# A change to a kernel

A Trainium2 kernel in raw Bass. Each change is traced through the code before it is run; then its result is given, and at the end why.

## The inputs

From the reference program:

~~~python
D_MODEL = 1024
BATCH = 1
SEQ = 1024
DEPTH = 2
GRID_W = 64
CTX_LEN = 256
D_MIX = 2 * D_MODEL
SSD_HEADS = 16
SSD_HEAD_DIM = 64
SSD_WIDTH = SSD_HEADS * SSD_HEAD_DIM
SSD_GROUPS = 4
SSD_HPG = SSD_HEADS // SSD_GROUPS
SSD_STATE = 128
SSD_GN = SSD_GROUPS * SSD_STATE
SSD_XBC = SSD_WIDTH + 2 * SSD_GN
SSD_DT = 2 * SSD_HEADS
SSD_CHUNK = 128
SHORT_CONV = 3
DIFF_HEADS = 4
DIFF_DIM = 64
DIFF_WIDTH = DIFF_HEADS * 2 * DIFF_DIM
DIFF_SCALE = DIFF_DIM ** -0.5
Q_BLOCK = 128
ROPE_BASE = 10000.0
ROPE_FREQS = DIFF_DIM // 4
HY_WIDTH = D_MIX - SSD_WIDTH - DIFF_WIDTH
HY_ORDER = 2
HY_BANDS = 16
HY_EMB = 1 + 2 * HY_BANDS
HY_HIDDEN = 64
HY_DECAY_FAST = 0.3
HY_DECAY_SLOW = 1.5
HY_DECAY_TARGET = 1e-2
HY_MIN_DECAY = math.log(HY_DECAY_TARGET) / HY_DECAY_SLOW
HY_MAX_DECAY = math.log(HY_DECAY_TARGET) / HY_DECAY_FAST
IN_SIZES = (SSD_WIDTH, SSD_XBC, SSD_DT, DIFF_WIDTH, DIFF_WIDTH, DIFF_WIDTH, DIFF_WIDTH, 3 * HY_WIDTH, HY_WIDTH)
N_IN = sum(IN_SIZES)
~~~

The reference program's inputs, by name, type and shape:

~~~text
x: float32 [1, 1024, 1024]
c: float32 [1, 1024]
ctx: float32 [1, 256, 1024]
c_ctx: float32 [1024]
w_ada: float32 [2, 1024, 3072]
b_ada: float32 [2, 3072]
w_in: float32 [2, 1024, 7200]
ssd_conv_w: float32 [2, 3, 2048]
ssd_conv_b: float32 [2, 2048]
ssd_dt_bias: float32 [2, 2, 16]
ssd_a_log: float32 [2, 2, 16]
ssd_d: float32 [2, 16]
ssd_norm_w: float32 [2, 1024]
diff_lambda: float32 [2, 4, 64]
hy_conv_w: float32 [2, 3, 1536]
hy_conv_b: float32 [2, 1536]
hy_w1: float32 [2, 33, 64]
hy_b1: float32 [2, 64]
hy_w2: float32 [2, 64, 64]
hy_b2: float32 [2, 64]
hy_w3: float32 [2, 64, 2048]
hy_b3: float32 [2, 2048]
hy_freq: float32 [2, 64]
hy_bias: float32 [2, 2, 512]
w_out: float32 [2, 2048, 1024]
ln_g: float32 [2, 1024]
ln_b: float32 [2, 1024]
~~~

## The kernel

This version passes the check below. Parts that the changes do not touch are left out, as marked.

~~~python
import math
from contextlib import ExitStack, contextmanager
import numpy as np
import concourse.bass as bass
from concourse import mybir
F32 = mybir.dt.float32
F32R = mybir.dt.float32r
ACT = mybir.ActivationFunctionType
ALU = mybir.AluOpType
AX = mybir.AxisListType
P = 128
D = 1024
KD = D // P
LAT, CTX = 1024, 256
T = CTX + LAT
TT = T // P
CT = CTX // P
DEPTH = 2
GRID_W = 64
HEADS, HD = 16, 64
GROUPS, HPG, NS = 4, 4, 128
AH, AD = 4, 64
HYW = 512
# ... lines 24 to 26 left out
KM = D_MIX // P
# ... lines 28 to 31 left out
BANK = 512
GW = 512
SIN_RANGE = 1.5 * 2.0 ** 23
Z0, XBC0, DT0, Q0, K0, V0, GD0, HP0, GH0, N_IN = 0, 1024, 3072, 3104, 3616, 4128, 4640, 5152, 6688, 7200
def lam_init(layer):
    return 0.8 - 0.6 * math.exp(-0.3 * layer)
def rope_tables():
# ... lines 39 to 41 left out
    row, col = tok // GRID_W, tok % GRID_W
# ... lines 43 to 110 left out
def stage(nc, *names):
    with ExitStack() as ctx:
        sems = [ctx.enter_context(nc.semaphore(n)) for n in names]
        yield ctx, sems
        nums = sorted(s.num for s in sems)
        starts = [n for n in nums if n - 1 not in nums]
        for first in starts:
            last = first
            while last + 1 in nums:
                last += 1
            nc.all_engine_barrier(sems_to_clear=range(first, last + 1))
def sb(nc, ctx, name, shape, dtype=F32):
    return ctx.enter_context(nc.sbuf_tensor(name, list(shape), dtype))
def ps(nc, ctx, name, cols):
    return ctx.enter_context(nc.psum_tensor(name, [P, cols], F32))
# ... lines 126 to 128 left out
def norm_stage(nc, tag, u_hi, u_lo, ident, src_lat, src_ctx, c, c_ctx, w_ada, b_ada, mod_dram):
# ... lines 130 to 132 left out
    with stage(nc, tag + "c_in", tag + "wada_first", tag + "wada0", tag + "wada1", tag + "wada2", tag + "bada", tag + "cond_ready",
               tag + "mod_mm", tag + "mod_ready", tag + "modT_mm", tag + "modT_ready",
               tag + "h_in0", tag + "h_in1", tag + "h_in2", tag + "var_ready", tag + "std_ready", tag + "rstd_ready", tag + "xn_ready",
               tag + "xT_ready", tag + "hi_ready", tag + "u_act", tag + "u_dve", tag + "lo_ready", tag + "dve_step", tag + "stored") as (ctx, sems):
        (c_in, wada_first, wada0, wada1, wada2, bada, cond_ready, mod_mm, mod_ready, modT_mm, modT_ready, h_in0, h_in1, h_in2, var_ready,
         std_ready, rstd_ready, xn_ready, xT_ready, hi_ready, u_act, u_dve, lo_ready, dve_step, stored) = sems
# ... lines 139 to 163 left out
        with nc.Block() as block:
# ... lines 165 to 196 left out
            def _(act):
                def turned(n):
# ... lines 199 to 201 left out
                    act.activation(u_hi[:, k, cols(b)], x_of(n), ACT.Identity, scale=scale, bias=shift).then_inc(hi_ready, 1)
# ... lines 203 to 218 left out
            def _(pool):
                for b, tiles in enumerate(batches):
                    pool.wait_ge(rstd_ready, b + 1)
                    for t in tiles:
                        pool.tensor_scalar(xn[:, t], xn[:, t], mv[:, 0, t:t + 1], mv[:, 3, t:t + 1], ALU.subtract, ALU.mult).then_inc(xn_ready, 1)
            @block.vector
            def _(dve):
                step = 0
                def statistics(b):
                    nonlocal step
                    dve.wait_ge(h_in[b], 16)
                    for t in batches[b]:
                        for i in range(2):
                            dve.bn_stats(st[:, t, i], xn[:, t, i * BANK:(i + 1) * BANK]).then_inc(dve_step, 1)
                    for i, t in enumerate(batches[b]):
                        dve.wait_ge(dve_step, step + 2 * (i + 1))
                        dve.bn_aggr(mv[:, 0:2, t], st[:, t]).then_inc(dve_step, 1)
                    step += 3 * len(batches[b])
                    ts = slice(batches[b][0], batches[b][-1] + 1)
                    dve.wait_ge(dve_step, step)
# ... lines 239 to 245 left out
                def remainders(b):
                    for n in range(KD * b, KD * (b + 1)):
# ... lines 248 to 255 left out
                        dve.tensor_tensor(u_lo[:, k, cols(b)], u[:, n % 4, 0:width(b)], u_hi[:, k, cols(b)], ALU.subtract).then_inc(lo_ready, 1)
# ... lines 257 to 264 left out
                dve.tensor_copy(modT[:].rearrange("p a b -> p (a b)"), pT[:, 0:4 * KD]).then_inc(modT_ready, 1)
# ... lines 266 to 349 left out
def weave(tiles, n_rope, chunks, pieces):
# ... lines 351 to 380 left out
    for m, (on_pe, on_dve, on_act) in enumerate(tiles):
        for p in range(POINTS):
            now += on_pe / POINTS
            if m < n_rope:
                continue
# ... lines 386 to 397 left out
        clock["DVE"] = max(clock["DVE"], clock["ACT"]) + on_dve if on_dve else clock["DVE"]
        clock["ACT"] = max(clock["ACT"], clock["DVE"] if on_dve else 0.0) + on_act
        clock["POOL"] = max(clock["POOL"], now) + 4.6
    for e in ("DVE", "ACT", "POOL", "SP"):
# ... lines 402 to 408 stand in the diff
    for kind, col, n, t0, dst, crow in runs:
        for i in range(n):
            tiles.append((kind, col + P * i, t0, dst, i, crow, shaped, silus, SCALE if col == Q0 else 1.0))
            shaped += kind not in ("gate", "keep")
# ... lines 413 to 417 left out
    chunks = [(J, o, q, tok) for J, tok, fwd_d, kf_d in filters for q in range(HYW // CW) for o in range(ORDER)]
    NCH = len(chunks)
    turns_before = [sum(c[0] // 2 for c in chunks[:i]) for i in range(NCH + 1)]
    f0 = min(tok for J, tok, fwd_d, kf_d in filters)
# ... lines 422 to 424 left out
    with stage(nc, tag + "w0_in", tag + "w1_in", tag + "tables_in", tag + "w_rounded", tag + "w_split", tag + "pad_ready", tag + "acc_ready", tag + "acc_free",
               tag + "swapped0", tag + "swapped1", tag + "conv_step", tag + "finished", tag + "silu_done", tag + "ctx_copied", tag + "qk_rounded", tag + "qk_split",
               tag + "stored0", tag + "stored1", tag + "mlp_in", tag + "w3_in", tag + "mat_in", tag + "dec_in", tag + "bias_in", tag + "mlp_mm", tag + "mlp_step", tag + "sin_done",
               tag + "w_step", tag + "e_mm", tag + "e_ready", tag + "fixed", tag + "squared", tag + "sq_added", tag + "norm_mm", tag + "norm_step", tag + "dft_step", tag + "r_ready",
               tag + "k_mm", tag + "k_read", tag + "skip_added", tag + "k_step", tag + "k_stored") as (ctx, sems):
        (w0_in, w1_in, tables_in, w_rounded, w_split, pad_ready, acc_ready, acc_free, swapped0, swapped1, conv_step, finished, silu_done, ctx_copied, qk_rounded, qk_split,
# ... lines 431 to 439 stand in the diff
        zero = sb(nc, ctx, tag + "zero", [P, 1])
        taps = sb(nc, ctx, tag + "taps", [P, 4, n_taps])
        late = sb(nc, ctx, tag + "late", [P, 2 * T + 2 * LAT], F32R)
        parts = late[:, 0:2 * T].rearrange("p (a t) -> p a t", a=2)
# ... lines 444 to 448 left out
        w3eo = sb(nc, ctx, tag + "w3eo", [HID + 1, 2, ORDER, HYW])
# ... lines 450 to 470 left out
        with nc.Block() as block:
            @block.sync
            def _(sp):
                def filter_load(kind, a):
                    if kind == "MAT":
                        J, tok, fwd_d, kf_d = filters[a]
# ... lines 477 to 480 left out
                        else:
                            sp.wait_ge(k_mm, turns_before[ORDER * HYW // CW])
                        sp.dma_start(mats[:, 0:4 * J + 2], fwd_d).then_inc(mat_in, 16)
                    elif kind == "DEC":
# ... lines 485 to 487 left out
                        sp.dma_start(dec[:, 0:J], decay_d[:, tok // P:tok // P + J, q * CW:(q + 1) * CW]).then_inc(dec_in, 16)
                    elif kind == "BI":
                        J, o, q, tok = chunks[a]
                        sp.wait_ge(r_ready, a + 1)
                        sp.dma_start(skip, bias_d[o, q * CW:(q + 1) * CW].partition_broadcast(P)).then_inc(bias_in, 16)
                    else:
                        J, o, q, tok = chunks[a]
                        kf_d = filters[a // (ORDER * HYW // CW)][3]
                        sp.wait_ge(k_step, 3 * (a + 1))
                        cols = slice(q * CW, (q + 1) * CW)
                        for s in range(J // 2):
                            sp.dma_start(kf_d[o][:, 4 * s:4 * s + 4, cols], K[:, s]).then_inc(k_stored, 16)
                        sp.dma_start(kf_d[o][:, 2 * J, cols], K_last).then_inc(k_stored, 16)
# ... lines 501 to 509 stand in the diff
                        with nc.allow_non_contiguous_dma(reason="conv taps onto the partitions"):
                            at = 0
                            for weights, bias in convs:
# ... lines 513 to 517 left out
                        sp.dma_start(feat, feat_d).then_inc(mlp_in, 16)
                        sp.dma_start(w1, w1_d).then_inc(mlp_in, 16)
                        sp.dma_start(w2, w2_d).then_inc(mlp_in, 16)
                        for j, v in enumerate((b1_d, b2_d, freq_d)):
                            sp.dma_start(vec[:, j:j + 1], v.rearrange("(p a) -> p a", a=1)).then_inc(mlp_in, 16)
                        sp.dma_start(w3[0:HID].rearrange("p a o n -> p (a o n)"), w3_d).then_inc(w3_in, 16)
                        sp.dma_start(w3[HID:HID + 1].rearrange("p a o n -> p (a o n)"), b3_d.rearrange("(a n) -> a n", a=1)).then_inc(w3_in, 16)
# ... lines 525 to 528 left out
            def _(pool):
# ... lines 530 to 541 left out
                        for half in range(2):
                            pool.wait_ge(sq_added, 2 * x + half)
                            pool.tensor_tensor(sum_sq, sum_sq, sq[:, half * 2 * CW:(half + 1) * 2 * CW], ALU.add).then_inc(sq_added, 1)
                pool.wait_ge(pad_ready, 1)
# ... lines 546 to 556 stand in the diff
            @block.tensor
            def _(pe):
                def bank_free(lay, i):
                    return lay * NP + i - 1 if i >= 2 else 1 + max(j for j in range(i, NP, 2))
# ... lines 561 to 585 left out
                def norm(c):
# ... lines 587 to 591 left out
                    for e in range(2):
                        mm = pe.matmul(S1[:, 0:CW], tri[:, 2], sum_sq[:, e * CW:(e + 1) * CW], start=(e == 0), stop=(e == 1))
# ... lines 594 to 614 left out
                def filter_mm(kind, a, b):
                    if kind == "M":
                        mlp(a, b)
                    elif kind == "E":
                        filter_rows(a, b)
                    elif kind == "N":
                        norm(a)
# ... lines 622 to 629 stand in the diff
                            for c, w in halves(0, T - t0):
                                a = (m % 2) * 3 * BANK + c
                                mm = pe.matmul(acc[:, a:a + w], (w_hi, w_lo)[wp][:, m % 2, k], (u_hi, u_lo)[up][:, k, t0 + c:t0 + c + w],
                                               start=(k == n == 0), stop=(k == KD - 1 and n == 2))
                        if k == KD - 1:
                            mm.then_inc(acc_ready, 1)
                        if (k + 1) % (KD // POINTS) == 0:
                            for item, x, y in slots["PE"][m][k // (KD // POINTS)]:
# ... lines 638 to 641 left out
            def _(act):
# ... lines 643 to 671 left out
                for m, (kind, col, t0, dst, i, crow, shaped, silus, gain) in enumerate(tiles):
# ... lines 673 to 675 left out
                    act.wait_ge(acc_ready, m + 1)
# ... lines 677 to 683 left out
                    else:
                        if kind == "rope" and t0 == 0:
                            act.activation(fin[:, s, 0:CTX], acc[:, a:a + CTX], ACT.Copy, scale=gain).then_inc(ctx_copied, 1)
                            ctx_copies += 1
                        elif t0 == 0:
                            act.activation(stg[:, 1:1 + CTX], acc[:, a:a + CTX], ACT.Copy).then_inc(ctx_copied, 1)
                            ctx_copies += 1
                        act.activation(stg[:, STG_LAT:STG_LAT + LAT], acc[:, a + CTX - t0:a + T - t0], ACT.Copy, scale=gain).then_inc(acc_free, 1)
# ... lines 692 to 696 left out
                        if kind == "rope":
# ... lines 698 to 701 left out
                            act.activation(parts[:, 0, t0:T], fin[:, s, t0:T], ACT.Copy).then_inc(qk_rounded, 1)
# ... lines 703 to 714 left out
            def _(dve):
                do = Steps(dve, dft_step)
                levels = {}
                def reduce_angle(lay, i):
# ... lines 719 to 727 left out
                    dve.tensor_scalar(b, b, SIN_RANGE, None, ALU.subtract).then_inc(mlp_step, 1)
# ... lines 729 to 734 left out
                def even_odd_weights():
                    dve.wait_ge(w3_in, 32)
                    dve.tensor_tensor(w3eo[:, 0], w3[:, 0], w3[:, 1], ALU.add).then_inc(w_step, 1)
                    dve.tensor_tensor(w3eo[:, 1], w3[:, 0], w3[:, 1], ALU.subtract).then_inc(w_step, 1)
# ... lines 739 to 808 left out
                dve.wait_ge(tables_in, 64 * len(convs) + 32)
                steps = 0
                for m, (kind, col, t0, dst, i, crow, shaped, silus, gain) in enumerate(tiles):
# ... lines 812 to 814 left out
                    if kind in ("gate", "keep"):
                        continue
                    dve.wait_ge(acc_free, m + 1)
                    if kind == "rope":
# ... lines 819 to 825 left out
                        dve.tensor_tensor(parts[:, 1, t0:T], fin[:, s, t0:T], parts[:, 0, t0:T], ALU.subtract).then_inc(qk_split, 1)
                        continue
# ... lines 828 to 835 left out
                    dve.scalar_tensor_tensor(fin[:, s, CTX:T], stg[:, STG_LAT + 1:STG_LAT + 1 + LAT], taps[:, 2, tile:tile + 1], cv[:, CTX + 1:], ALU.mult, ALU.add).then_inc(conv_step if kind == "conv_gated" else finished, 1)
                    if kind == "conv_gated":
                        steps += 1
                        dve.wait_ge(conv_step, steps)
# ... lines 840 to 857 stand in the diff
        tmp = sb(nc, ctx, tag + "tmp", [P, 4, TT * H2])
        dts = sb(nc, ctx, tag + "dts", [P, TT, H2])
# ... lines 860 to 866 stand in the diff
        pl = ps(nc, ctx, tag + "pl", 2 * BANK)
        pt = ps(nc, ctx, tag + "pt", 3 * BANK)
        N = TT * H2
        flat = "p t h -> p (t h)"
        lam = pl[:, 0:N].rearrange("p (t h) -> p t h", h=H2)
        end = pl[:, BANK:BANK + N].rearrange("p (t h) -> p t h", h=H2)
        with nc.Block() as block:
            @block.sync
            def _(sp):
                with nc.allow_non_contiguous_dma(reason="128 columns of w_in"):
                    sp.dma_start(wdt[:], w_in[:, DT0:DT0 + P].rearrange("(k p) n -> p k n", p=P)).then_inc(wdt_in, 16)
# ... lines 878 to 884 stand in the diff
            def _(pe):
                pe.wait_ge(wdt_split, 2)
                for k in range(KD):
                    for n, (up, wp) in enumerate(PASSES):
                        for c, w in halves(0, T):
                            mm = pe.matmul(pt[:, c:c + w], wdt_s[wp][:, k], u[up][:, k, c:c + w], start=(k == n == 0), stop=(k == KD - 1 and n == 2))
                mm.then_inc(dt_mm, 1)
                for t in range(TT):
                    if t == 1:
                        pe.wait_ge(dt_copied, 1)
# ... lines 895 to 900 stand in the diff
                        if t == 0:
                            pe.wait_ge(wv_split, k + 1)
                        for n, (up, wp) in enumerate(PASSES):
# ... lines 904 to 918 stand in the diff
                for k in range(0, KD):
# ... lines 920 to 925 stand in the diff
                act.activation(alog[:], alog[:], ACT.Exp).then_inc(act_step, 1)
                act.wait_ge(dve_step, 2)
                act.activation(tmp[:, 1], tmp[:, 1], ACT.Exp, scale=-1.0).then_inc(act_step, 1)
                act.wait_ge(act_step, 2)
                act.activation(tmp[:, 1], tmp[:, 1], ACT.Ln, bias=1.0).then_inc(act_step, 1)
                act.wait_ge(ldt_step, 1)
# ... lines 932 to 945 stand in the diff
                    return v[:].unsqueeze(1).to_broadcast([P, TT, H2])
                x3 = tmp[:, 0].rearrange("p (t h) -> p t h", h=H2)
                dve.wait_ge(wdt_in, 16)
                dve.tensor_copy(wdt_s[0][:], wdt[:]).then_inc(wdt_split, 1)
                dve.wait_ge(wdt_split, 1)
                dve.tensor_tensor(wdt_s[1][:], wdt[:], wdt_s[0][:], ALU.subtract).then_inc(wdt_split, 1)
                dve.wait_ge(dt_mm, 1)
                dve.tensor_copy(dtT[:], pt[0:H2, 0:T]).then_inc(dt_copied, 1)
                dve.wait_ge(dtT_mm, 1)
                dve.wait_ge(vec_in, 32)
                dve.tensor_tensor(x3, pd[:, 0:N].rearrange("p (t h) -> p t h", h=H2), bc(bias), ALU.add).then_inc(dve_step, 1)
                dve.wait_ge(dve_step, 1)
                dve.scalar_tensor_tensor(tmp[:, 1], tmp[:, 0], -1.0, tmp[:, 0], ALU.mult, ALU.max).then_inc(dve_step, 1)
                dve.tensor_scalar(tmp[:, 2], tmp[:, 0], 0.0, None, ALU.max).then_inc(dve_step, 1)
                dve.wait_ge(act_step, 3)
                dve.wait_ge(dve_step, 3)
                dve.tensor_tensor(dt.rearrange(flat), tmp[:, 1], tmp[:, 2], ALU.add).then_inc(dve_step, 1)
                dve.wait_ge(dve_step, 4)
                dve.tensor_tensor(x3, dt, bc(alog), ALU.mult).then_inc(dve_step, 1)
                dve.wait_ge(dve_step, 5)
                dve.tensor_scalar(tmp[:, 3], tmp[:, 0], -1.0, None, ALU.mult).then_inc(dve_step, 2)
                dve.tensor_scalar(ldt[:].rearrange(flat), dt.rearrange(flat), 1e-37, None, ALU.max).then_inc(ldt_step, 1)
                dve.wait_ge(la_mm, 1)
                dve.tensor_copy(la, lam).then_inc(la_ready, 1)
                dve.wait_ge(la_ready, 1)
                dve.wait_ge(ldt_step, 2)
# ... lines 972 to 982 stand in the diff
C1, C3 = math.cos(math.pi / 8), math.cos(3 * math.pi / 8)
class Steps:
    def __init__(self, engine, sem):
        self.engine, self.sem, self.n = engine, sem, 0
# ... lines 987 to 989 left out
    def sub(self, out, a, b):
        self.engine.tensor_tensor(out, a, b, ALU.subtract).then_inc(self.sem, 1)
# ... lines 992 to 1140 left out
def attention_hyena_stage(nc, tag, layer, first_tile, ident, lam_vecs, qk_d, v_d, gate_d, hp_d, kf_d, fwd_d, inv_d, o_d):
# ... lines 1142 to 1159 left out
    before = [sum(batches[:n]) for n in range(NU + 1)]
    with stage(nc, tag + "lam_in", tag + "s00_in", tag + "s01_in", tag + "s10_in", tag + "s11_in", tag + "v0_in", tag + "v1_in",
# ... lines 1162 to 1166 left out
               tag + "q_mm", tag + "q_copied", tag + "z_step", tag + "out_ready", tag + "hy_stored") as (ctx, sems):
        (lam_in, s00_in, s01_in, s10_in, s11_in, v0_in, v1_in, lam_step, lam_exp, scored, maxed, exped, mix_step, mixed, turned, turned_copied,
         pv_done, squared, log_done, rms_ready, scaled, o_turned, gated, stored0, stored1) = sems[:25]
        u_in, x_in, k_in = sems[25:29], sems[29:33], sems[33:35]
        (kn_in, mats_in, rows_turned, rows_copied, dft_step, r_ready, x_mm, prod_step, y_ready, q_mm, q_copied, z_step, out_ready, hy_stored) = sems[35:]
# ... lines 1172 to 1192 left out
        lam = sb(nc, ctx, tag + "lam", [P, 4])
# ... lines 1194 to 1200 left out
        pt = sb(nc, ctx, tag + "pt", [P, 2, 2, P])
# ... lines 1202 to 1211 left out
        with nc.Block() as block:
            @block.sync
            def _(sp):
                def load(h):
# ... lines 1216 to 1218 left out
                    for m in range(2):
                        lo = row + AD * m
                        for part in range(2):
                            at = slice(AD * part, AD * (part + 1))
                            sp.dma_start(q_s[at, s, m, t0:].bitcast(F32), qk_d[part, lo:lo + AD, t0:]).then_inc(score_in[s][m], 16)
                            sp.dma_start(k_hi[at, s, m].bitcast(F32), qk_d[0, HYW + lo:HYW + lo + AD]).then_inc(score_in[s][m], 16)
                            sp.dma_start(k_lo[at, s, m].bitcast(F32), qk_d[1, HYW + lo:HYW + lo + AD]).then_inc(score_in[s][m], 16)
                    sp.dma_start(v_s[:, s], v_d.rearrange("(t p) n -> p t n", p=P)[:, :, row:row + P]).then_inc(value_in[s], 16)
# ... lines 1227 to 1277 left out
            def _(pe):
# ... lines 1279 to 1307 left out
                def turn_out(n):
                    pe.wait_ge(scaled, n + 1)
                    pe.transpose(pT[:, 2 * P:3 * P], o_t[:, n % 2], ident[:, :]).then_inc(o_turned, 1)
# ... lines 1311 to 1855 left out
def hyena_stage(nc, tag, J, tok0, ident, hp_d, kf_d, fwd_d, inv_d, o_d):
# ... lines 1857 to 1859 left out
    with stage(nc, tag + "v_in", tag + "x1_in", tag + "x2_in", tag + "mats_in", tag + "k0_in", tag + "k1_in", tag + "turned", tag + "tok_ready",
# ... lines 1861 to 1879 left out
        with nc.Block() as block:
            @block.sync
            def _(sp):
                sp.dma_start(xg[:], rows(0)).then_inc(v_in, 16)
                sp.dma_start(x1T, rows(HYW)).then_inc(x1_in, 16)
# ... lines 1885 to 1888 left out
                sp.dma_start(xg[:], rows(2 * HYW)).then_inc(x2_in, 16)
# ... lines 1890 to 1947 left out
            def _(act):
                for i in range(2 * J):
                    act.wait_ge(turned, i + 1)
                    dst = u[:, :, i] if i < J else x1[:, :, i - J]
                    act.activation(dst, pX[:, (i % 2) * BANK:(i % 2) * BANK + HYW].rearrange("p (h n) -> p h n", h=2), ACT.Copy).then_inc(tok_ready, 1)
                for i, (o, h, k) in enumerate(turns):
                    act.wait_ge(q_mm, i + 1)
                    act.activation(R[:, h, k].rearrange("p a n -> p (a n)"), pQ[:, (i % 4) * BANK:(i % 4 + 1) * BANK], ACT.Copy).then_inc(q_ready, 1)
            @block.vector
            def _(dve):
# ... lines 1958 to 1963 left out
                def products(o, h):
                    dve.wait_ge(k_in[o], 16)
                    for k in range(J):
# ... lines 1967 to 1981 left out
                        dve.tensor_tensor(R[:, h, k, 0], t[:, 0], t[:, 3], ALU.subtract).then_inc(prod_step, 1)
# ... lines 1983 to 2007 left out
def output_stage(nc, tag, first_tile, tri, o_d, w_out, norm_w, mod_d, ln_g, ln_b, h_lat, h_ctx, dst_lat, dst_ctx):
    tiles = list(range(first_tile, TT))
    NT = len(tiles)
    with stage(nc, tag + "w0_in", tag + "w1_in", tag + "w2_in", tag + "nw_in", tag + "vec_in", tag + "o_in", tag + "h_in", tag + "w_rounded", tag + "w_split", tag + "o_rounded", tag + "o_split", tag + "squared",
               tag + "sq_mm", tag + "out_mm", tag + "ms_ready", tag + "rms_ready", tag + "a_read", tag + "b_read", tag + "h_read", tag + "step",
               tag + "var_ready", tag + "std_ready", tag + "done", tag + "stored0", tag + "stored1") as (ctx, sems):
        (w0_in, w1_in, w2_in, nw_in, vec_in, o_in, h_in, w_rounded, w_split, o_rounded, o_split, squared, sq_mm, out_mm, ms_ready, rms_ready, a_read, b_read, h_read, step,
         var_ready, std_ready, done, stored0, stored1) = sems
        stored = (stored0, stored1)
        w_in = (w0_in, w1_in, w2_in)
        WS = len(w_in)
        w_hi = sb(nc, ctx, tag + "w_hi", [P, KM, D], F32R)
        w_lo = sb(nc, ctx, tag + "w_lo", [P, KM, D], F32R)
# ... lines 2021 to 2034 left out
        with nc.Block() as block:
            @block.sync
            def _(sp):
# ... lines 2038 to 2046 left out
                for k in range(KM):
                    if k >= WS:
                        sp.wait_ge(w_split, k - WS + 1)
                    sp.dma_start(rows[:, k % WS], w_out[k * P:(k + 1) * P]).then_inc(w_in[k % WS], 16)
                    if k == 0:
                        load_o(0)
                for i in range(2):
                    sp.dma_start(gate[:, i], mod_d[i].partition_broadcast(P)).then_inc(vec_in, 16)
                sp.dma_start(gb[:, 0], ln_g.partition_broadcast(P)).then_inc(vec_in, 16)
                sp.dma_start(gb[:, 1], ln_b.partition_broadcast(P)).then_inc(vec_in, 16)
                for i in range(NT):
# ... lines 2058 to 2061 left out
                    else:
                        sp.wait_ge(w_split, KM)
                    load_h(i)
            @block.tensor
            def _(pe):
                for i in range(NT):
# ... lines 2068 to 2077 left out
                    for acc, first, last in ((pA, 0, SSD_TILES), (pB, SSD_TILES, KM)):
                        if first and i:
                            pe.wait_ge(b_read, i)
                        for k in range(first, last):
                            if i == 0:
                                pe.wait_ge(w_split, k + 1)
# ... lines 2084 to 2089 left out
            def _(act):
# ... lines 2091 to 2098 left out
                def square(i):
# ... lines 2100 to 2105 left out
                    act.activation(o_hi[:, i % 2], oT[:], ACT.Copy).then_inc(o_rounded, 1)
                act.wait_ge(nw_in, 16)
                for k in range(KM):
                    act.wait_ge(w_in[k % WS], 16 * (k // WS + 1))
                    act.activation(w_hi[:, k], rows[:, k % WS], ACT.Copy, scale=nw[:, k:k + 1] if k < SSD_TILES else 1.0).then_inc(w_rounded, 1)
# ... lines 2111 to 2122 left out
            def _(dve):
                def split(i):
                    dve.wait_ge(squared, i + 1)
                    dve.wait_ge(o_rounded, i + 1)
                    dve.tensor_tensor(o_lo[:, i % 2], oT[:], o_hi[:, i % 2], ALU.subtract).then_inc(o_split, 1)
                dve.wait_ge(nw_in, 16)
                for k in range(KM):
                    dve.wait_ge(w_rounded, k + 1)
                    raw = rows[:, k % WS]
                    if k < SSD_TILES:
                        dve.scalar_tensor_tensor(w_lo[:, k], raw, nw[:, k:k + 1], w_hi[:, k], ALU.mult, ALU.subtract).then_inc(w_split, 1)
                    else:
                        dve.tensor_tensor(w_lo[:, k], raw, w_hi[:, k], ALU.subtract).then_inc(w_split, 1)
                    if k == 1:
                        split(0)
                dve.wait_ge(vec_in, 64)
                n = 0
                for i, t in enumerate(tiles):
# ... lines 2141 to 2170 left out
                    dve.tensor_scalar(r[:, s], r[:, s], mv[:, 3:4], mv[:, 7:8], ALU.subtract, ALU.mult).then_inc(step, 1)
# ... lines 2172 to 2176 left out
def hybrid_backbone(nc, a, out):
# ... lines 2178 to 2184 left out
    v_d = dram("v_d", [T, HYW])
    gate_d = dram("gate_d", [512, T])
    hp_d = dram("hp_d", [1536, T])
    las_d = dram("las_d", [2, 4 * HEADS, T])
    o_d = dram("o_d", [D_MIX, T])
    KF = {J: dram("kf%d_d" % J, [ORDER, P, 2 * J + 1, HYW]) for J in (CT, LAT // P)}
    with ExitStack() as ctx:
        ident = sb(nc, ctx, "ident", [P, P])
        tri = sb(nc, ctx, "tri", [P, 3, P])
        small = sb(nc, ctx, "small", [P, 3, TT, 2 * HEADS])
        with stage(nc, "const_in") as (_, (const_in,)):
            with nc.Block() as block:
                @block.sync
                def _(sp):
                    sp.dma_start(ident[:], a["c_ident"]).then_inc(const_in, 16)
                    sp.dma_start(tri[:], a["c_tri"]).then_inc(const_in, 16)
                    sp.wait_ge(const_in, 32)
        for layer in range(DEPTH):
            need_ctx = layer < DEPTH - 1
            t0 = 0 if need_ctx else CTX
            g = "l%d_" % layer
            h_lat, h_ctx = (a["x"][0], a["ctx"][0]) if layer == 0 else (h_d[CTX:T], h_d[0:CTX])
            with ExitStack() as uctx:
# ... lines 2208 to 2217 stand in the diff
                              + [run for i in range(HYW // P) for run in
                                 (("keep", GH0 + P * i, 1, t0, None, None), ("conv_gated", HP0 + 2 * HYW + P * i, 1, t0, hp_d[2 * HYW + P * i:2 * HYW + P * (i + 1)], hy_row + 2 * HYW // P + i))],
                              [(a["ssd_conv_w"][layer], a["ssd_conv_b"][layer]), (a["hy_conv_w"][layer], a["hy_conv_b"][layer])],
                              a["c_cos"], a["c_sin"], tri, a["c_feat"], a["c_decay"], filters,
                              a["hy_w1"][layer], a["hy_b1"][layer], a["hy_w2"][layer], a["hy_b2"][layer], a["hy_w3"][layer], a["hy_b3"][layer],
                              a["hy_freq"][layer], a["hy_bias"][layer])
            attention_hyena_stage(nc, g + "at_", layer, t0 // P, ident, a["diff_lambda"][layer], qk_d, v_d, gate_d, hp_d, KF[LAT // P], a["c_fwd_at"], a["c_inv_at"], o_d)
            ssd_stage(nc, g + "sd_", t0 // P, tri, ident, small, a["ssd_d"][layer], a["c_sel"], xbc_d, las_d, gate_z, o_d)
            if need_ctx:
                hyena_stage(nc, g + "ctxh_", CT, 0, ident, hp_d, KF[CT], a["c_fwd_ctx"], a["c_inv_ctx"], o_d)
            dst = h_d[CTX:T] if need_ctx else out[0]
            output_stage(nc, g + "o_", t0 // P, tri, o_d, a["w_out"][layer], a["ssd_norm_w"][layer], mod_d, a["ln_g"][layer], a["ln_b"][layer],
                         h_lat, h_ctx, dst, h_d[0:CTX])
INPUTS = ["x", "c", "ctx", "c_ctx", "w_ada", "b_ada", "w_in", "ssd_conv_w", "ssd_conv_b", "ssd_dt_bias", "ssd_a_log", "ssd_d",
# ... lines 2232 to 2244 left out
~~~

## The check

Each version is built for the chip and then run in the instruction-level simulator with its race detector on. The run must end, and the outputs must be finite and agree with the reference within bounds. A version can fail by a data race, a semaphore race, a deadlock, NaN or inf, wrong values, a read of memory that it has not written, or a refusal by the build. The simulator fills memory that was never written with NaN and refuses most reads of bytes that still belong to an earlier tile. The race detector takes semaphore waits and drains, with what follows from them, as order. Queue order serves between TensorE's matmuls and transposes, except in the row-tile case below; on another engine it does not order a compute instruction's write after an earlier compute instruction's read, whatever the distance. It also counts as data races, when nothing orders them, two engines on one PSUM bank and 32-partition quadrant, reads included; two matmuls from different row tiles of one tiling mode into one bank and quadrant; and two Pool instructions in which different Q7 cores both read or both write the same 16 partitions, the cores being counted from each operand's start partition. A wait on an engine's compute instruction covers its earlier compute instructions. Most reads of SBUF or PSUM bytes last written under another tensor's name are refused, padding included.

## Change 1, to the kernel above

~~~diff
--- before.py
+++ after.py
@@ -402,7 +402,7 @@
         slots[e][-1] += [item[:3] for item in work[e][at[e]:]]
     slots["PE"][-1][0] = [item[:3] for item in work["PE"][at["PE"]:]]
     return slots
-def project_stage(nc, tag, u_hi, u_lo, w_in, runs, convs, cos_d, sin_d, tri, feat_d, decay_d, filters, w1_d, b1_d, w2_d, b2_d, w3_d, b3_d, freq_d, bias_d):
+def project_stage(nc, tag, u_hi, u_lo, wt, w_hi, w_lo, w_in, runs, convs, cos_d, sin_d, tri, feat_d, decay_d, filters, w1_d, b1_d, w2_d, b2_d, w3_d, b3_d, freq_d, bias_d):
     CW = P
     n_taps = sum(bias.shape[0] // P for _, bias in convs)
     tiles, shaped, silus = [], 0, 0
@@ -431,9 +431,6 @@
          stored0, stored1, mlp_in, w3_in, mat_in, dec_in, bias_in, mlp_mm, mlp_step, sin_done, w_step, e_mm, e_ready, fixed, squared, sq_added, norm_mm, norm_step, dft_step, r_ready,
          k_mm, k_read, skip_added, k_step, k_stored) = sems
         w_in_sem, stored, swapped = (w0_in, w1_in), (stored0, stored1), (swapped0, swapped1)
-        wt = sb(nc, ctx, tag + "wt", [P, 2, KD, P])
-        w_hi = sb(nc, ctx, tag + "w_hi", [P, 2, KD, P], F32R)
-        w_lo = sb(nc, ctx, tag + "w_lo", [P, 2, KD, P], F32R)
         fin = sb(nc, ctx, tag + "fin", [P, 2, T])
         stg = sb(nc, ctx, tag + "stg", [P, T + 3])
         cv = sb(nc, ctx, tag + "cv", [P, T + 1])
@@ -501,9 +498,10 @@
                 for m, (kind, col, t0, dst, i, crow, shaped, silus, gain) in enumerate(tiles):
                     for item, a, b in slots["SP"][m]:
                         filter_load(item, a)
+                    if m >= 4:
+                        sp.wait_ge(w_split, m - 3)
                     if m >= 2:
-                        sp.wait_ge(w_split, m - 1)
-                    sp.dma_start(wt[:, m % 2], w_in[:, col:col + P].rearrange("(k p) n -> p k n", p=P)).then_inc(w_in_sem[m % 2], 16)
+                        sp.dma_start(wt[:, m % 2], w_in[:, col:col + P].rearrange("(k p) n -> p k n", p=P)).then_inc(w_in_sem[m % 2], 16)
                     if m == 1:
                         sp.dma_start(cos, cos_d).then_inc(tables_in, 16)
                         sp.dma_start(sin, sin_d).then_inc(tables_in, 16)
@@ -546,11 +544,12 @@
                 for m in range(NT):
                     for item, c, s in slots["POOL"][m]:
                         filter_sum(c, s)
-                    pool.wait_ge(w_in_sem[m % 2], 16 * (m // 2 + 1))
-                    if m >= 2:
-                        pool.wait_ge(acc_ready, m - 1)
+                    if m < 2:
+                        continue
+                    pool.wait_ge(w_in_sem[m % 2], 16 * (m // 2))
+                    pool.wait_ge(acc_ready, m - 1)
                     pool.tensor_tensor(w_hi[:, m % 2], wt[:, m % 2], zero[:].unsqueeze(2).to_broadcast([P, KD, P]), ALU.add).then_inc(w_rounded, 1)
-                    pool.wait_ge(w_rounded, m + 1)
+                    pool.wait_ge(w_rounded, m - 1)
                     pool.tensor_tensor(w_lo[:, m % 2], wt[:, m % 2], w_hi[:, m % 2], ALU.subtract).then_inc(w_split, 1)
                 for item, c, s in slots["POOL"][NT]:
                     filter_sum(c, s)
@@ -622,8 +621,8 @@
                     else:
                         spectra(a, b)
                 for m, (kind, col, t0, dst, i, crow, shaped, silus, gain) in enumerate(tiles):
-                    pe.wait_ge(w_split, m + 1)
                     if m >= 2:
+                        pe.wait_ge(w_split, m - 1)
                         pe.wait_ge(acc_free, m - 1)
                     for k in range(KD):
                         for n, (wp, up) in enumerate(PASSES):
@@ -840,18 +839,20 @@
                         dve.tensor_tensor(fin[:, s, t0:T], fin[:, s, t0:T], fin[:, 1 - s, t0:T], ALU.mult).then_inc(finished, 1)
                 for item, x, y in slots["DVE"][NT]:
                     filter_dve(item, x, y)
-def v_dt_stage(nc, tag, u_hi, u_lo, w_in, tri, ident, dt_bias, a_log, v_d, las_d, small):
+def v_dt_stage(nc, tag, u_hi, u_lo, w_in, tri, ident, dt_bias, a_log, v_d, las_d, small, first_cols, wt, w_hi, w_lo):
     to_end, whole, grow = (small[:, i] for i in range(3))
     H2 = 2 * HEADS
-    with stage(nc, tag + "wv_in", tag + "wdt_in", tag + "wdt_split", tag + "wv_rounded", tag + "wv_split", tag + "vec_in", tag + "v_mm", tag + "v_copied", tag + "v_out", tag + "dt_mm", tag + "dt_copied", tag + "dtT_mm",
-               tag + "dve_step", tag + "act_step", tag + "la_mm", tag + "la_ready", tag + "laT_mm", tag + "laT_ready", tag + "ldt_step", tag + "la_out") as (ctx, sems):
-        wv_in, wdt_in, wdt_split, wv_rounded, wv_split, vec_in, v_mm, v_copied, v_out, dt_mm, dt_copied, dtT_mm, dve_step, act_step, la_mm, la_ready, laT_mm, laT_ready, ldt_step, la_out = sems
+    VB = 5
+    with stage(nc, tag + "wv_in", tag + "wdt_in", tag + "wdt_split", tag + "wv_rounded", tag + "wv_split", tag + "vec_in", tag + "v_mm", tag + "v_copied", tag + "dt_mm", tag + "dt_copied", tag + "dtT_mm",
+               tag + "dve_step", tag + "act_step", tag + "la_mm", tag + "la_ready", tag + "laT_mm", tag + "laT_ready", tag + "ldt_step", tag + "la_out", tag + "next0_in", tag + "next1_in", tag + "next_rounded", tag + "next_split", *(tag + "v_out%d" % s for s in range(VB))) as (ctx, sems):
+        wv_in, wdt_in, wdt_split, wv_rounded, wv_split, vec_in, v_mm, v_copied, dt_mm, dt_copied, dtT_mm, dve_step, act_step, la_mm, la_ready, laT_mm, laT_ready, ldt_step, la_out, next0_in, next1_in, next_rounded, next_split, *v_out = sems
+        next_in = (next0_in, next1_in)
         wv = sb(nc, ctx, tag + "wv", [P, KD, HYW])
         wv_s = [sb(nc, ctx, tag + "wv" + part, [P, KD, HYW], F32R) for part in ("_hi", "_lo")]
         wdt = sb(nc, ctx, tag + "wdt", [P, KD, P])
         wdt_s = [sb(nc, ctx, tag + "wdt" + part, [P, KD, P], F32R) for part in ("_hi", "_lo")]
         u = (u_hi, u_lo)
-        vb = sb(nc, ctx, tag + "vb", [P, TT, HYW])
+        vb = sb(nc, ctx, tag + "vb", [P, VB, HYW])
         dtT = sb(nc, ctx, tag + "dtT", [H2, T])
         bias = sb(nc, ctx, tag + "bias", [P, H2])
         alog = sb(nc, ctx, tag + "alog", [P, H2])
@@ -860,7 +861,6 @@
         ldt = sb(nc, ctx, tag + "ldt", [P, TT, H2])
         pair = sb(nc, ctx, tag + "pair", [P, TT, 2, H2])
         la, dt = pair[:, :, 0], dts[:]
-        laT = sb(nc, ctx, tag + "laT", [2 * H2, T])
         laS = sb(nc, ctx, tag + "laS", [2 * H2, 2, T], F32R)
         pv = ps(nc, ctx, tag + "pv", 2 * BANK)
         pd = ps(nc, ctx, tag + "pd", BANK)
@@ -878,7 +878,9 @@
                 sp.dma_start(bias[:], dt_bias.rearrange("a h -> (a h)").partition_broadcast(P)).then_inc(vec_in, 16)
                 sp.dma_start(alog[:], a_log.rearrange("a h -> (a h)").partition_broadcast(P)).then_inc(vec_in, 16)
                 sp.dma_start(wv[:], w_in[:, V0:V0 + HYW].rearrange("(k p) n -> p k n", p=P)).then_inc(wv_in, 16)
-                sp.wait_ge(laT_ready, 3)
+                for n, col in enumerate(first_cols):
+                    sp.dma_start(wt[:, n], w_in[:, col:col + P].rearrange("(k p) n -> p k n", p=P)).then_inc(next_in[n], 16)
+                sp.wait_ge(laT_ready, 2)
                 sp.dma_start(las_d.rearrange("a h t -> h a t"), laS[:].bitcast(F32)).then_inc(la_out, 16)
                 sp.wait_ge(la_out, 16)
             @block.tensor
@@ -895,6 +897,17 @@
                         for s in range(TT):
                             mm = pe.transpose(pd[:, s * H2:(s + 1) * H2], dtT[:, s * P:(s + 1) * P], ident[0:H2, 0:H2])
                         mm.then_inc(dtT_mm, 1)
+                    if t == 4:
+                        pe.wait_ge(dve_step, 7)
+                        da = tmp[:, 3].rearrange("p (t h) -> p t h", h=H2)
+                        pe.matmul(lam[:, :, 0:HEADS], tri[:, 0], da[:, :, 0:HEADS], start=True, stop=True)
+                        pe.matmul(lam[:, :, HEADS:H2], tri[:, 1], da[:, :, HEADS:H2], start=True, stop=True)
+                        pe.matmul(pl[:, BANK:BANK + N], tri[:, 2], tmp[:, 3], start=True, stop=True).then_inc(la_mm, 1)
+                    if t == 7:
+                        pe.wait_ge(la_ready, 2)
+                        for n in range(TT):
+                            mm = pe.transpose(pt[0:2 * H2, n * P:(n + 1) * P], pair[:, n].rearrange("p a h -> p (a h)"), ident[:, :])
+                        mm.then_inc(laT_mm, 1)
                     if t >= 2:
                         pe.wait_ge(v_copied, t - 1)
                     for k in range(KD):
@@ -904,15 +917,6 @@
                             mm = pe.matmul(pv[:, (t % 2) * BANK:(t % 2 + 1) * BANK], u[up][:, k, t * P:(t + 1) * P], wv_s[wp][:, k],
                                            start=(k == n == 0), stop=(k == KD - 1 and n == 2))
                     mm.then_inc(v_mm, 1)
-                pe.wait_ge(dve_step, 7)
-                da = tmp[:, 3].rearrange("p (t h) -> p t h", h=H2)
-                pe.matmul(lam[:, :, 0:HEADS], tri[:, 0], da[:, :, 0:HEADS], start=True, stop=True)
-                pe.matmul(lam[:, :, HEADS:H2], tri[:, 1], da[:, :, HEADS:H2], start=True, stop=True)
-                pe.matmul(pl[:, BANK:BANK + N], tri[:, 2], tmp[:, 3], start=True, stop=True).then_inc(la_mm, 1)
-                pe.wait_ge(la_ready, 2)
-                for t in range(TT):
-                    mm = pe.transpose(pt[0:2 * H2, t * P:(t + 1) * P], pair[:, t].rearrange("p a h -> p (a h)"), ident[:, :])
-                mm.then_inc(laT_mm, 1)
             @block.gpsimd
             def _(pool):
                 pool.wait_ge(wv_in, 16)
@@ -920,6 +924,12 @@
                     pool.tensor_copy(wv_s[0][:, k], wv[:, k]).then_inc(wv_rounded, 1)
                     pool.wait_ge(wv_rounded, k + 1)
                     pool.tensor_tensor(wv_s[1][:, k], wv[:, k], wv_s[0][:, k], ALU.subtract).then_inc(wv_split, 1)
+                for n in range(2):
+                    pool.wait_ge(next_in[n], 16)
+                    pool.tensor_copy(w_hi[:, n], wt[:, n]).then_inc(next_rounded, 1)
+                    pool.wait_ge(next_rounded, n + 1)
+                    pool.tensor_tensor(w_lo[:, n], wt[:, n], w_hi[:, n], ALU.subtract).then_inc(next_split, 1)
+                pool.wait_ge(next_split, 2)
             @block.scalar
             def _(act):
                 act.wait_ge(vec_in, 32)
@@ -932,14 +942,17 @@
                 act.activation(ldt[:].rearrange(flat), ldt[:].rearrange(flat), ACT.Ln).then_inc(ldt_step, 1)
                 for t in range(TT):
                     act.wait_ge(v_mm, t + 1)
-                    act.activation(vb[:, t], pv[:, (t % 2) * BANK:(t % 2 + 1) * BANK], ACT.Copy).then_inc(v_copied, 1)
+                    if t >= VB:
+                        act.wait_ge(v_out[t % VB], 16 * (t // VB))
+                    act.activation(vb[:, t % VB], pv[:, (t % 2) * BANK:(t % 2 + 1) * BANK], ACT.Copy).then_inc(v_copied, 1)
                     act.wait_ge(v_copied, t + 1)
-                    act.dma_start(v_d[t * P:(t + 1) * P], vb[:, t]).then_inc(v_out, 16)
+                    act.dma_start(v_d[t * P:(t + 1) * P], vb[:, t % VB]).then_inc(v_out[t % VB], 16)
                 act.wait_ge(dve_step, 8)
                 act.activation(to_end.rearrange(flat), to_end.rearrange(flat), ACT.Exp).then_inc(act_step, 1)
                 act.activation(whole.rearrange(flat), pl[:, BANK:BANK + N], ACT.Exp).then_inc(act_step, 1)
                 act.activation(grow, la, ACT.Exp)
-                act.wait_ge(v_out, 16 * TT)
+                for s in range(VB):
+                    act.wait_ge(v_out[s], 16 * (TT // VB))
             @block.vector
             def _(dve):
                 def bc(v):
@@ -972,11 +985,9 @@
                 dve.tensor_tensor(pair[:, :, 1], la, ldt[:], ALU.subtract).then_inc(la_ready, 1)
                 dve.tensor_tensor(to_end, end, la, ALU.subtract).then_inc(dve_step, 1)
                 dve.wait_ge(laT_mm, 1)
-                dve.tensor_copy(laT[:], pt[0:2 * H2, 0:T]).then_inc(laT_ready, 1)
+                dve.tensor_copy(laS[:, 0], pt[0:2 * H2, 0:T]).then_inc(laT_ready, 1)
                 dve.wait_ge(laT_ready, 1)
-                dve.tensor_copy(laS[:, 0], laT[:]).then_inc(laT_ready, 1)
-                dve.wait_ge(laT_ready, 2)
-                dve.tensor_tensor(laS[:, 1], laT[:], laS[:, 0], ALU.subtract).then_inc(laT_ready, 1)
+                dve.tensor_tensor(laS[:, 1], pt[0:2 * H2, 0:T], laS[:, 0], ALU.subtract).then_inc(laT_ready, 1)
                 dve.wait_ge(act_step, 5)
                 dve.tensor_tensor(to_end.rearrange(flat), to_end.rearrange(flat), dt.rearrange(flat), ALU.mult).then_inc(dve_step, 1)
 R2 = math.sqrt(0.5)
@@ -2208,10 +2219,13 @@
                 u_hi = sb(nc, uctx, g + "u_hi", [P, KD, T], F32R)
                 u_lo = sb(nc, uctx, g + "u_lo", [P, KD, T], F32R)
                 norm_stage(nc, g + "n_", u_hi, u_lo, ident, h_lat, h_ctx, a["c"], a["c_ctx"], a["w_ada"][layer], a["b_ada"][layer], mod_d)
-                v_dt_stage(nc, g + "v_", u_hi, u_lo, a["w_in"][layer], tri, ident, a["ssd_dt_bias"][layer], a["ssd_a_log"][layer], v_d, las_d, small)
+                wt = sb(nc, uctx, g + "wt", [P, 2, KD, P])
+                w_hi = sb(nc, uctx, g + "w_hi", [P, 2, KD, P], F32R)
+                w_lo = sb(nc, uctx, g + "w_lo", [P, 2, KD, P], F32R)
+                v_dt_stage(nc, g + "v_", u_hi, u_lo, a["w_in"][layer], tri, ident, a["ssd_dt_bias"][layer], a["ssd_a_log"][layer], v_d, las_d, small, (Q0, Q0 + P), wt, w_hi, w_lo)
                 hy_row = a["ssd_conv_b"].shape[1] // P
                 filters = [(LAT // P, CTX, a["c_fwd_lat"], KF[LAT // P])] + ([(CT, 0, a["c_fwd_ctx"], KF[CT])] if need_ctx else [])
-                project_stage(nc, g + "p_", u_hi, u_lo, a["w_in"][layer],
+                project_stage(nc, g + "p_", u_hi, u_lo, wt, w_hi, w_lo, a["w_in"][layer],
                               [("rope", Q0, 4, t0, qk_d[:, 0:512], None), ("rope", K0, 4, 0, qk_d[:, 512:1024], None),
                                ("gate", GD0, 4, t0, gate_d, None), ("gate", Z0, 8, t0, gate_z, None), ("conv_silu", XBC0, 16, 0, xbc_d, 0),
                                ("conv", HP0, 2 * HYW // P, t0, hp_d, hy_row)]
~~~

### Trace

1. Hunks in order.
 - `project_stage` takes `wt, w_hi, w_lo` as arguments, and its three local allocations go.
 - Project SP: loads only for m >= 2, and `w_split` is waited only for m >= 4, at m-3.
 - Project Pool: m < 2 is skipped; waits become `16 * (m // 2)` and `w_rounded` m-1.
 - Project PE: `w_split` is waited from m = 2, at m-1.
 - `v_dt_stage`: new arguments, `VB = 5`, five `v_out` semaphores, four `next*` semaphores, `vb` cut to 5 slots, `laT` removed.
 - v SP: two `wt` loads; the `laT_ready` wait drops to 2.
 - v PE: the `lam`/`end` matmuls move to t == 4, and the `pair` transposes to t == 7.
 - v Pool: rounds and splits two tiles.
 - v ACT: ring of 5. v DVE: `laS` is built directly from `pt`.
 - Backbone: the three buffers are allocated in `uctx`, and the columns (Q0, Q0+P) are passed.

2. Unpacking. The stage names run from wv_in through dtT_mm (11), dve_step through la_out (8), next0_in through next_split (4), then five v_out. The unpack lists the same 23 in the same order, then `*v_out`. The lists agree.

3. Does the v stage fit in SBUF? Bytes per partition:
 - u_hi and u_lo: 2 x 8 x 1280 x 4 = 81920.
 - wt, w_hi, w_lo: 3 x 8192 = 24576, running 106496.
 - wv and its two parts: 3 x 16384 = 49152, running 155648.
 - wdt three times: 12288, running 167936.
 - vb: 5 x 512 x 4 = 10240, running 178176. dtT: 5120, running 183296.
 - bias and alog: 256, running 183552. tmp: 5120, running 188672.
 - dts 1280, ldt 1280, pair 2560: running 193792.
 - laS: 2 x 1280 x 4 = 10240, running 204032.
 - ident 512, tri 1536, small 3840: total 209920.
 The Trainium skill on SBUF gives 224 KiB active less 16 KiB of DMA scratch, about 208 KiB or 212992 bytes. That leaves about 3,000 bytes. The project stage keeps its old total, since the same buffers merely moved to an outer scope. PSUM stays at 2+1+2+3 = 8 banks.

4. Who writes tiles 0 and 1? v SP loads `wt[:, n]` from col Q0 and Q0+128, `next_in[n]` reaching 16. The first run is `("rope", Q0, 4, ...)`, so tiles 0 and 1 have exactly those columns. Pool waits `next_in[n]` 16, copies to `w_hi[:, n]`, waits `next_rounded` n+1, and subtracts to `w_lo[:, n]`. The operands are SBUF, [P, 8, 128], legal for Pool; the rounding copy has the form of the `wv_s[0]` copy. Pool then waits `next_split` 2 before the stage barrier. Project PE can therefore read both slots at m = 0, 1 without its own wait. The names are unchanged between stages, so the bytes belong to the same tensors.

5. Project counters. SP at m = 2, 3 overwrites `wt` slots whose last reads ended before `pool.wait_ge(next_split, 2)` and the barrier. SP at m = 4 waits `w_split` 1, which is tile 2's split, the previous occupant of slot 0. Pool at m = 2 waits `w_in_sem[0]` 16, m = 3 waits `w_in_sem[1]` 16, m = 4 waits 32. Two loads on one semaphore are never both in flight, because the m = 4 load follows Pool's split of tile 2. For a middle m = 20: load wait 160 equals ten loads (2, 4, ..., 20) of 16. At the last tile m = NT-1, SP waits the split of tile NT-3 and PE waits count NT-2, which is all the splits there are.

6. Project overwrites of w_hi/w_lo. Pool at m = 2 waits `acc_ready` 1, so PE has finished tile 0. At m = 4 it waits `acc_ready` 3; PE tile 2 began only after `w_split` 1, so Pool's own earlier read of `w_hi[:, 0]` is also covered. `w_rounded` at m = 2 is 1, matching `m - 1`. These close.

7. Did PE's removed wait at m = 0, 1 carry something else? It passed on Pool's `pad_ready` wait. PE's tile 0 needs only u, w_hi and w_lo. Filter items are skipped by `if m < n_rope: continue` in the printed placement, so the early ones come after m = 2, where `w_split` is waited again. ACT's writes of `fin` and `stg` for tile 0 formerly followed `pad_ready` through PE. The extent of the pad writes and ACT's early waits are left out. If the pad writes touch only the pad columns, the ACT ranges `STG_LAT:STG_LAT + LAT` miss them. This stays a residual risk, not a finding.

8. v PE at t == 4 waits `dve_step` 7. DVE needs `dtT_mm` (issued at t == 1), `act_step` 3 (ACT before its copy loop, needing `dve_step` 2), then reaches 4, 5 and 7 by the increment of 2. Nothing there waits on v tiles, so no cycle forms. No other increment can give 7, since 8 needs `la_mm`. The `pl` banks have no reader before `la_mm`. The v group of t = 3 was closed, and `pl` and `pv` are different banks, so `start=True` clears nothing live.

9. v PE at t == 7 waits `la_ready` 2. DVE needs `la_mm` (t == 4) and `ldt_step` 2, which ACT gives before its loop. This is reachable. The transposes overwrite `pt[0:64]`, last read by DVE's `dtT` copy, covered by `dt_copied` at t == 1. The loop reuses n, but n is reassigned in the pass loop; `mm` gets its `laT_mm` increment before it is rebound. ACT's later read of `pl` bank 1 waits `dve_step` 8, after DVE's read of `end`. DVE reads `pt` while PE writes `pv` and ACT reads `pv`: separate banks.

10. `laS` without `laT`. `laS[:, 0]` is copied from `pt`, `laT_ready` 1 is waited, then `pt - laS[:, 0]` is written to `laS[:, 1]`, count 2. Is the operand pair legal? The Trainium skill on PSUM allows one PSUM tensor input per VectorE instruction; the other is SBUF. `pt` is not written again, so the value equals the old one. SP waits 2, matching the two increments; a wait of 3 would have hung.

11. Ring of 5 on ACT. t = 0..4 write fresh slots. At t = 5, `v_out[0]` is waited at 16; at t = 9, `v_out[4]` at 16. The Trainium skill on DMA says only the full 16 means all data landed; each slot has its own semaphore and one DMA in flight, so a partial count from another cannot satisfy it. The final wait is 16 x 2 = 32 for each, all stores accounted for. ACT waits `v_copied` t+1 before each store, and PE's `v_copied` t-1 for `pv` is unchanged. ACT's new wait depends on a DMA only.

12. Stage ends. `la_out`, all `v_out`, `next_in` and `next_split` are waited before the barrier that clears them. DVE's last multiply waits `act_step` 5, which ACT reaches after v_mm 10 and `dve_step` 8; both come without it.

13. Weighing. No fault appears in the printed lines. The riskiest new access is project PE's unwaited read of `w_hi`/`w_lo` at m = 0, 1, closed by `pool.wait_ge(next_split, 2)` and the barrier. What remains is the margin of about 3,000 bytes and the unseen pad writes of step 7. The forecast is a pass.

Verdict before the run: it passes the check (chance of passing: 85 in 100).

### Result

The version passed the check. It also gave the right result on a Trainium2 chip.

## Why change 1 passed

A near version deadlocked:

~~~text
DeadlockException: Deadlock detected!
simulate(): machine quiescent with 41 timeline(s) still parked — deadlock:
  core 0 I-1029: parked on SemWait { wait: SyncWait { sync_type: semaphore, id: 132, ant_name: Some("l0_v_v_mm"), wait_mode: sem_ge_imm, wait_value: Some(8), wait_reg: None }, receive_overhead_ns: 4 }
  core 0 I-1085: parked on SemWait { wait: SyncWait { sync_type: semaphore, id: 138, ant_name: Some("l0_v_act_step"), wait_mode: sem_ge_imm, wait_value: Some(5), wait_reg: None }, receive_overhead_ns: 7 }
[cut]
~~~

From that version to this one:

~~~diff
--- before.py
+++ after.py
@@ -906,6 +906,6 @@
                     if t == 7:
                         pe.wait_ge(la_ready, 2)
-                        for t in range(TT):
-                            mm = pe.transpose(pt[0:2 * H2, t * P:(t + 1) * P], pair[:, t].rearrange("p a h -> p (a h)"), ident[:, :])
+                        for n in range(TT):
+                            mm = pe.transpose(pt[0:2 * H2, n * P:(n + 1) * P], pair[:, n].rearrange("p a h -> p (a h)"), ident[:, :])
                         mm.then_inc(laT_mm, 1)
                     if t >= 2:
~~~

The easiest place to break is the transpose block moved to `if t == 7:`. It now sits inside `for t in range(TT)`, and the code after it still uses `t`. With `for n in range(TT):`, `t` stays 7. The PE then waits `v_copied` at `t - 1` = 6, and ACT can supply that from tiles already multiplied. Reusing `n` is harmless because `for n, (up, wp) in enumerate(PASSES)` sets it again.

The near version looped over `t`, and Python left `t` at 9. `pe.wait_ge(v_copied, t - 1)` then asked for 8 copies before the eighth `v_mm` increment. ACT at its own t = 7 was parked on `l0_v_v_mm` at 8 (I-1029), having made 7 copies, so the two waited on each other. The PE's own line is cut from the message, so its park on `v_copied` is likely, derived from the code. I-1085 on `l0_v_act_step` at 5 is DVE's late wait. It shows that the transposes and both `laS` writes had been passed, and that only ACT's tail was missing. The rule comes from the code: a Python loop variable keeps its last value, and a semaphore wait needs an increment issued independently of it.

The trace in hindsight. Step 9 decided it: it examined the transposes moved to t == 7, found `la_ready` 2 reachable, and noted that the reused `n` is reassigned in the pass loop. It did not state that the outer `t` must stay 7 for `pe.wait_ge(v_copied, t - 1)`, which is exactly what the near version broke. Step 3's sum recounts to 209920 of about 208 KiB, about 3,000 bytes spare, and the build accepted it. Step 7 rested on left-out lines for the pad writes and ACT's early waits; the pass settles that doubt for the checked run. Step 13 named the unwaited read of `w_hi`/`w_lo` as the riskiest access. It is closed as stated, but the near version's fault was in the moved PE block.

To carry over. When a block with its own Python loop is moved inside another loop, check that it does not rebind the outer variable, and recompute every later wait in that trip with the value the variable then holds.
